# A change to a kernel

A Trainium2 kernel in raw Bass. Each change is traced through the code before it is run; then its result is given, and at the end why.

## The inputs

From the reference program:

~~~python
D_MODEL = 1024
BATCH = 1
SEQ = 512
DEPTH = 1
A_WIDTH = 256
A_GROUPS = 4
A_GDIM = A_WIDTH // A_GROUPS
CHUNK = 128
B_WIDTH = 256
POOL_WINDOWS = (2, 4, 8, 16)
B_GROUPS = len(POOL_WINDOWS)
B_GDIM = B_WIDTH // B_GROUPS
C_HEADS = 4
C_HEAD_DIM = 64
C_VDIM = 2 * C_HEAD_DIM
C_QK_WIDTH = C_HEADS * 2 * C_HEAD_DIM
C_V_WIDTH = C_HEADS * C_VDIM
Q_BLOCK = 128
N_BUCKETS = 32
MAX_EXACT = 16
MAX_DISTANCE = 128
IN_COLS = 2 * A_WIDTH + B_WIDTH + 2 * C_QK_WIDTH + C_V_WIDTH
N_BRANCH = 3
D_FF = 2816
CONV_WIDTH = 3
EPS = 1e-6
MEM_LEN = 256
A_HEADS = 8
A_HEAD_DIM = 64
A_WIDTH_2 = A_HEADS * A_HEAD_DIM
MOBA_BLOCK = 256
MOBA_TOPK = 3
G_HEADS = 4
G_WIDTH = D_MODEL - A_WIDTH_2
G_HEAD_V = G_WIDTH // G_HEADS
G_KEY_WIDTH = G_WIDTH // 2
G_HEAD_K = G_KEY_WIDTH // G_HEADS
G_GATE_RANK = 16
G_GATE_NORM = 16.0
G_CHUNK = 64
MIX_WIDTH = A_WIDTH_2 + G_WIDTH
IN_SPLITS = (A_WIDTH_2, A_WIDTH_2, A_WIDTH_2, G_KEY_WIDTH, G_KEY_WIDTH, G_WIDTH, G_GATE_RANK, G_WIDTH)
X_HEADS = 4
def setup_inputs(seed=0):
    out = dict(first_inputs(seed))
    for name, value in second_inputs(seed + 1).items():
        if name != "x":
            out[name + "_2"] = value
    return out
def setup_inputs(seed=0):
    import zlib
    import numpy as np
    out = dict(_drawn_inputs(seed))
    spreads = {}
    factors = {'b_gate': 8.0,
     'sgu_ln_g': 3.821,
     'sgu_ln_b': 8.0,
     'sgu_b': 2.968,
     'diff_lam': 6.582,
     'conv_b': 8.0,
     'b_gate_2': 2.76,
     'g_norm_2': 3.052,
     'norm_xattn_2': 8.0,
     'norm_mem_2': 7.251,
     'norm_mlp_2': 5.9}
    for name, (base, spread) in spreads.items():
        noise = np.random.default_rng([zlib.crc32(name.encode()), seed]).standard_normal(out[name].shape)
        drawn = base * np.exp(spread * noise) if base else spread * noise
        out[name] = jnp.asarray(drawn.astype(out[name].dtype))
    for name, factor in factors.items():
        out[name] = (out[name] * factor).astype(out[name].dtype)
    return out
~~~

## The kernel

This version passes the check below. Parts that the changes do not touch are left out, as marked.

~~~python
import math
import numpy as np
import concourse.bass as bass
from concourse import mybir
F32 = mybir.dt.float32
F32R = mybir.dt.float32r
U32 = mybir.dt.uint32
ALU = mybir.AluOpType
ACT = mybir.ActivationFunctionType
AX_X = mybir.AxisListType.X
P = 128
D = 1024
KT = D // P
T = 512
# ... lines 15 to 26 left out
LINE = 640
# ... lines 28 to 41 left out
M = 256
# ... lines 43 to 56 left out
CHUNK = 128
# ... lines 58 to 65 left out
    at = 0
# ... lines 67 to 74 left out
class Panel:
    def __init__(self, first, step=0, i=0):
# ... lines 77 to 79 left out
        row = first - UNITS1 if first >= P_END1 else first
# ... lines 81 to 84 left out
class Counted:
    def __init__(self, sem, before):
        self.sem, self.before = sem, before
    def at(self, n):
        return self.before + n
# ... lines 90 to 100 left out
        self.pair = PLAIN1 // 4 * (c == 0) + i
# ... lines 102 to 133 left out
class Up2:
    def __init__(self, u):
        self.index = P_FF2 + u
        self.slot = self.index % RING
        row = P_FF2 - UNITS1 + u
# ... lines 139 to 155 left out
        self.eng, self.sem, self.n, self.per, self.i = eng, sem, 0, 0, 0
# ... lines 157 to 177 left out
def semaphores(nc):
# ... lines 179 to 205 left out
    (s.pv_done, s.o_evac, s.gated, s.o_squared) = named(
        "pv_done o_evac gated o_squared")
    (s.ocol_done, s.omean_ready, s.opow_done) = named(
        "ocol_done omean_ready_rows_scaled opow_done")
# ... lines 210 to 237 left out
    (s.og_evac, s.og_squared, s.gcol_done, s.gmean_ready) = named(
        "og_evac og_squared gcol_done gmean_ready")
# ... lines 240 to 247 left out
    (s.xturned_ready, s.xpv_done, s.ox_hi, s.ox_ready) = named(
        "xturned_ready xpv_done ox_hi ox_ready")
    (s.acted2, s.act2_hi, s.act2_ready, s.final_scaled) = named(
# ... lines 251 to 257 stand in the diff
    s.load = named(" ".join(f"load{n}" for n in range(RING)))
    s.x_in = named(" ".join(f"x_raw_in{n}" for n in range(4)))
    uses = [uses_of1(h) for h in range(2)]
    sums = 2 * sum(GROUPS1) + 4 * CHUNKS1
    s.block_in1 = ([Counted(sem, 32) for sem in s.x_in],
                   [Counted(s.line_in, 32), Counted(s.lines_out, 32), Counted(s.first_in, 16), Counted(s.early_in, 64)])
    s.base_in1 = Counted(s.consts_in, 16), Counted(s.vec_in, 16)
    s.block_copied1, s.xn_ready = Counted(s.m_summed, KT), Counted(s.yab_written, 4)
    s.x_gained, s.xn_hi, s.xn_lo = Counted(s.m_hi, KT), Counted(s.m_hi, 2 * KT), Counted(s.m_ready, KT)
    s.combined1 = Counted(s.va_gelu, 1)
    s.summed1 = Counted(s.v_normed, 1)
    s.taken1 = Counted(s.ln_pow, 1)
    s.seeded1 = Counted(s.lam_exps, 1)
    s.gate_in, s.late_in = Counted(s.vec_in, 16 + 16 * uses[1]), Counted(s.consts_in, 16 + 16 * uses[0])
    s.base_in = Counted(s.consts_in, 32 + 16 * uses[0]), Counted(s.vec_in, 48 + 16 * uses[1])
    s.block_in = ([Counted(sem, 32 + 16 * uses[0]) for sem in s.x_in],
                  [Counted(sem, 16 * len(range(n, P_FF2 - UNITS1 + PLAIN2, RING))) for n, sem in enumerate(s.load)])
    s.added_in1 = named("added_in0 added_in1")
    s.added_in = [Counted(sem, 32 * n) for sem, n in zip(s.added_in1, uses)]
    s.block_copied, s.block_taken = Counted(s.tapped, FT1), Counted(s.conved, FT1)
    s.x_scaled, s.x_combined = Counted(s.gelued, FT1), Counted(s.acted, FT1)
    s.xs_hi, s.xs_ready = Counted(s.act_hi, FT1), Counted(s.act_ready, FT1)
    s.rectified = Counted(s.act_steps, 1)
    s.combined = Counted(s.va_gelu, 1 + FT1 // 2)
    s.summed = Counted(s.v_normed, 1 + sums)
    s.taken = Counted(s.ln_pow, 1 + 6 * CHUNKS1)
    s.seeded = Counted(s.lam_exps, 1 + CHUNKS1)
    s.x_turned = Counted(s.line_done, 1)
# ... lines 286 to 292 stand in the diff
def build(nc, dram, out):
    s = semaphores(nc)
    b = place(nc)
    scratch = nc.dram_tensor("bias_lines", (HEADS, P * LINE), F32).ap()
# ... lines 297 to 313 left out
KB = 1024
def place(nc):
    b = Names()
    base = (nc.sbuf_base + 31) // 32 * 32
    def at(name, offset, shape, dt=F32):
        return nc.alloc_sbuf_tensor_at(name, [P] + shape, dt, offset=base + int(offset))
    off = [112 * KB]
    def nxt(name, shape, dt=F32):
        start = off[0]
        off[0] += (4 * int(np.prod(shape)) + 31) // 32 * 32
        return at(name, start, shape, dt)
    b.x = nxt("x", [KT, T])
    b.hh = nxt("hh", [KT, T], F32R)
    b.hl = nxt("hl", [KT, T], F32R)
    b.stage = nxt("stage", [RING, D])
    b.wh = nxt("wh", [RING, D], F32R)
    b.wl = nxt("wl", [RING, D], F32R)
    b.rrow = nxt("rrow", [T])
    b.sumsq = nxt("sumsq", [T])
# ... lines 333 to 338 stand in the diff
    b.small = nxt("small", [96])
    b.mx = nxt("mx", [8])
    b.neg = nxt("neg", [8])
    b.sums = nxt("sums", [8])
    b.rec = nxt("rec", [8])
    b.turn = nxt("turn", [8])
    b.small2 = nxt("small2", [64])
    R = lambda kb: kb * KB
    b.qk = at("qk", R(0), [8, T])
    b.v = at("v", R(16), [TT, 512])
    b.qh = at("qh", R(24), [T], F32R)
    b.ql = at("ql", R(26), [T], F32R)
    b.kh = at("kh", R(28), [T], F32R)
# ... lines 352 to 370 left out
    b.poolw = at("poolw", R(74) + 4 * 4 * (T + 16), [2, 64])
    b.pool = at("pool", R(84), [2, T])
    b.onehot = at("onehot", R(96), [T])
# ... lines 374 to 380 stand in the diff
    b.ycl = at("ycl", R(24), [4, T], F32R)
    b.mh = at("mh", R(56), [8, T], F32R)
    b.ml = at("ml", R(72), [8, T], F32R)
# ... lines 384 to 413 left out
    b.gsq = at("gsq", 128 * KB, [4, T])
    parts = 128 * KB
    b.ke = at("ke", parts, [2, 2 * T])
    b.ee = at("ee", parts + 8 * KB, [2, 2 * T])
# ... lines 418 to 423 stand in the diff
    b.wgu = at("wgu", R(109), [256])
    b.yh2 = at("yh2", R(68), [KT, T], F32R)
    b.yl2 = at("yl2", R(84), [KT, T], F32R)
# ... lines 427 to 459 left out
    b.ps = nc.alloc_psum_tensor("ps", [P, 8, 512], F32)
    b.ident = b.consts[:, 0, :]
    b.ones = b.consts[:, 1, :]
# ... lines 463 to 465 left out
    b.expo = sm[:, 8:24]
    b.omean = sm[:, 24:40]
# ... lines 468 to 474 left out
    b.ln_rs = b.omean[:, 0:4]
    b.ln_var = b.omean[:, 4:8]
# ... lines 477 to 484 left out
    b.gmean = b.small2[:, 32:48]
# ... lines 486 to 531 left out
def f32(ap):
    return ap.bitcast(F32)
# ... lines 534 to 541 left out
    at = VEC[name]
    return b.vec[:, bass.ds(at + k, 1)] if not isinstance(k, int) else b.vec[:, at + k:at + k + 1]
def sync_program(nc, sp, s, b, dram, scratch, out):
# ... lines 545 to 577 left out
    def load_row(row, before):
        sp.wait_ge(s.lo_ready, before + 1)
        sp.dma_start(b.stage[:, row % RING, :], stream[row]).then_inc(s.load[row % RING], 16)
# ... lines 581 to 584 left out
    for row in range(P_UP // RING * RING, P_UP):
# ... lines 586 to 633 left out
    for row in range(start + RING, RING * lap):
# ... lines 635 to 639 left out
    for row in range(end // RING * RING, end + RING):
        load_row(row, row + UNITS1 - RING)
# ... lines 642 to 678 left out
    for t, sem, count in ((2, s.final_scaled, 1), (3, s.rows_scaled.sem, s.rows_scaled.at(1)),
                          (0, s.rows_scaled.sem, s.rows_scaled.at(2)), (1, s.final_scaled, 2)):
# ... lines 681 to 683 left out
def scalar_program(nc, act, s, b, dram, scratch, line_dram, out):
    A = nc.scalar.activation
    def AR(*args, **kw):
        act.wait_ge(s.vec_in, 16)
        return A(*args, **kw)
# ... lines 689 to 695 left out
    def x_parts(k, name, evac, sums=None):
# ... lines 697 to 700 left out
        AR(b.hh[:, k, :], b.x[:, k, :], ACT.Copy, scale=col(b, name, k)).then_inc(s.x_hi, 1)
    def x_square(k, half):
        AR(b.tmp[:, half, :], b.x[:, k, :], ACT.Square).then_inc(s.x_squared, 1)
    def row(n):
        act.wait_ge(s.row_done, n)
        A((b.rrow1 if n == 2 else b.rrow)[:], b.ps[:, 7, :], ACT.Copy).then_inc(s.row_ready, 1)
    act.wait_ge(s.steps, 1)
    A(b.mx[:, 0:1], b.expo[:, 0:1], ACT.Copy)
    half = D // 2
    act.wait_ge(s.first_in, 16)
    A(b.wh[:, 0, 0:half], b.stage[:, 0, 0:half], ACT.Copy).then_inc(s.first_hi, 1)
    act.wait_ge(s.load[0], 16)
    A(b.wh[:, 0, half:D], b.stage[:, 0, half:D], ACT.Copy).then_inc(s.hi_ready, 1)
    act.wait_ge(s.vec_in, 16)
# ... lines 715 to 724 left out
    for t in range(TT):
        act.wait_ge(s.x_in[t], 32)
        A(b.rows[:, t, :], b.rows[:, t, :], ACT.Square, scale=1.0 / 32,
          accum_out=b.sums[:, t:t + 1]).then_inc(s.x_squared, KT // TT)
    hi(Panel(P_U + RING))
    row(1)
# ... lines 731 to 757 left out
    def gate(g, half, dst, evac):
        act.wait_ge(s.evac, evac + 1)
        bias = b.half_bg[:, g:g + 1] if isinstance(g, int) else b.half_bg[:, bass.ds(g, 1)]
        AR(dst, b.tmp[:, half, :], ACT.Tanh, bias=bias, scale=0.5).then_inc(s.gated, 1)
# ... lines 762 to 766 left out
    with act.Fori(0, 4) as i:
        act.dma_start(b.bias[:], bias_tile(scratch, i)).then_inc(s.bias_in, 16)
        act.wait_ge(s.evac, E_K + 4)
        AR(b.qh[:], b.qk[:, i, :], ACT.Copy, scale=0.125).then_inc(s.qk_hi, 1)
        AR(b.kh[:], b.qk[:, 4 + i, :], ACT.Copy).then_inc(s.qk_hi, 1)
        act.wait_ge(s.evac, E_V + 4)
        AR(b.vh[:], b.v[:, :, bass.ds(P * i, P)], ACT.Copy).then_inc(s.v_hi, 1)
# ... lines 774 to 785 left out
                    act.wait_ge(s.turned, 4 * i + kb + 1)
                    w = (TT - kb) * P
                    A(b.th[:, turned_offset(kb):turned_offset(kb) + w], b.ps[:, 5 + kb % 2, 0:w],
                      ACT.Copy).then_inc(s.turned_hi, 1)
# ... lines 790 to 803 stand in the diff
        if u == 1:
            for k in range(4):
                act.wait_ge(s.yab_written, k + 1)
                A(b.yabh[:, k, :], b.yab[:, k, :], ACT.Copy).then_inc(s.yab_hi, 1)
        if 3 <= u < 7:
            h = u - 3
            act.wait_ge(s.o_normed, h + 1)
            A(b.ych[:, h, :], b.o[:, h, :], ACT.Copy, scale=b.subln).then_inc(s.yc_hi, 1)
    act.wait_ge(s.yab_ready, 4)
    act.wait_ge(s.yc_ready, 4)
    for i in range(2):
        for u in range(4):
            hi(Panel(P_PROJ + u + RING + RING * i))
            act.wait_ge(s.m_summed, 4 * i + u + 1)
            AR(b.mh[:, 4 * i + u, :], b.tmp[:, 0, :], ACT.Copy, scale=0.5).then_inc(s.m_hi, 1)
# ... lines 819 to 864 left out
    def tap1(j, a, waits):
        act.wait_ge(s.evac, waits)
        act.wait_ge(s.acted, j - j % 2)
        AR(b.cb[:, a, :], b.gb[:, a, :], ACT.Identity, bias=col(b, "conv_b", j),
           scale=col(b, "conv2", j)).then_inc(s.tapped, 1)
# ... lines 870 to 893 left out
    def gain_x(k):
        m, j = divmod(k, 2)
        tokens = lambda ap: ap.rearrange("p (h c) -> p h c", h=2)
        AR(b.xn[j][:, 0:2, m, :], tokens(b.x[:, k, :]), ACT.Copy,
           scale=col(b, "ffn_norm_g", k)).then_inc(s.x_gained.sem, 1)
# ... lines 899 to 906 left out
    def x11_parts():
        act.wait_ge(s.panel_done, Up1(PLAIN1 - 1).index + 1)
        act.wait_ge(s.xn_lo.sem, s.xn_lo.at(XN_LO.index("X11T") + 1))
        high, low = xn_parts(b, "X11")
        A(high, f32(b.x11h[:]), ACT.Copy).then_inc(s.xn_hi.sem, 1)
# ... lines 912 to 939 left out
    for c in range(CHUNKS1):
        for i in range(GROUPS1[c]):
# ... lines 942 to 945 left out
            pair = own.pair - 1 if i or c == 0 else None
# ... lines 947 to 989 left out
    def next_hi(k):
        AR(b.hh[:, k, :], b.x[:, k, :], ACT.Copy, scale=b.gg[:, k:k + 1]).then_inc(s.x_hi, 1)
    def next_squares(n, k):
        if n > 4:
            act.wait_ge(s.sums, 18 + n - 2)
        AR(b.sq1[:, n % 4, :] if n else b.sumsq[:], b.x[:, k, :], ACT.Square).then_inc(s.x_squared, 1)
        if n > 4:
            act.wait_ge(s.sums2, n - 2)
        AR(b.sq2[:, n % 4, :] if n else b.sum2[:], b.x[:, k, :], ACT.Square,
           scale=col(b, "final_norm_g", k)).then_inc(s.x_second, 1)
# ... lines 1000 to 1015 left out
def bias_tile(scratch, h):
    row = scratch[h, P - 1:P - 1 + (LINE - 1) * P]
# ... lines 1018 to 1021 left out
def vector_program(nc, dve, s, b):
    V = nc.vector
# ... lines 1024 to 1026 left out
    def lo(p):
        dve.wait_ge(s.hi_ready, p.index + 1)
        wh, wl = parts_of(b, p)
        if isinstance(p.index, int) and p.index == P_GLR:
            rest, stage = gate_rest(wh), gate_rest(b.stage[:, p.stage, :])
            V.tensor_tensor(rest, stage, f32(rest), ALU.subtract).then_inc(s.lo_ready, 1)
# ... lines 1033 to 1037 left out
    def x_rest(k, name, count):
        dve.wait_ge(s.x_hi, count)
        scale = b.gg[:, bass.ds(k, 1)] if name == "gg" else col(b, name, k)
# ... lines 1041 to 1050 left out
    V.memset(b.rrow[:], 0.0).then_inc(s.blank_set, 1)
# ... lines 1052 to 1093 left out
        ins = V.tensor_scalar(b.va[:, t, :], b.ps[:, 2 + t // 2, 256 * (t % 2):256 * (t % 2) + 256],
                              b.rs[:, t:t + 1], None, ALU.mult)
# ... lines 1096 to 1119 left out
    every, high, low = slice(0, P), slice(64, P), slice(0, 64)
# ... lines 1121 to 1124 left out
    for parts, src in ((low, b.s1), (high, b.s2)):
# ... lines 1126 to 1132 left out
    for parts, src in ((low, b.s1), (high, b.s2)):
# ... lines 1134 to 1171 left out
    def score_pair(i, qb, before, biases):
        w = P * (qb + 1)
        for c in range(2):
            n = 4 * c + qb
            dve.wait_ge(s.score_done, 8 * i + 8 * before + 2 * qb + c + 1)
            V.memset(b.turn[:, n:n + 1], 0.0)
            V.tensor_tensor_reduce(b.s[:, c, pairs_offset(qb):pairs_offset(qb + 1)],
                                   b.ps[:, 4 + 2 * (qb % 2) + c, 0:w], biases[c][:, (TT - 1 - qb) * P:T], 1.0, -3.0e38,
                                   ALU.add, ALU.max, b.mx[:, n:n + 1]).then_inc(s.scored, 1)
        dve.wait_ge(s.scored, 8 * i + 8 * before + 2 * qb + 2)
        V.tensor_scalar(b.neg[:, qb::TT], b.mx[:, qb::TT], -1.0, None, ALU.mult).then_inc(s.negated, 1)
    HEAD_STEPS = 1 + 4 + 2
    with dve.Fori(0, 4) as i:
# ... lines 1185 to 1223 left out
                    V.tensor_tensor(b.tl[:, at:at + w], b.ps[:, 5 + kb % 2, 0:w], f32(b.th[:, at:at + w]),
                                    ALU.subtract).then_inc(s.turned_ready, 1)
        dve.wait_ge(s.pv_done, i + 1)
# ... lines 1227 to 1238 stand in the diff
                                ALU.subtract).then_inc(s.yab_ready, 1)
        if 3 <= u < 7:
            h = u - 3
# ... lines 1242 to 1329 left out
    def normalise(name):
        x, tokens = xn_block(b, name), one if name in ("X11T", "X12") else two
# ... lines 1332 to 1405 left out
    def take1(c, n, j, tiles, tokens, bank, op):
# ... lines 1407 to 1409 left out
        V.tensor_tensor(b.x[:, tiles, tokens], b.x[:, tiles, tokens], sums, op).then_inc(s.taken1.sem, 1)
    one, two = slice(M, T), slice(0, M)
# ... lines 1412 to 1457 left out
    for c in range(CHUNKS1):
# ... lines 1459 to 1465 left out
        for i in range(GROUPS1[c]):
# ... lines 1467 to 1470 left out
            pair = own.pair - 1 if i or c == 0 else None
# ... lines 1472 to 1559 left out
def gpsimd_program(nc, pool, s, b, dram):
    G = nc.gpsimd
    G.memset(b.lines[0:HEADS, T:LINE], NEG).then_inc(s.lines_set, 1)
    def power(n):
        pool.wait_ge(s.mean_ready, n)
        G.tensor_tensor(b.rs, b.mean, b.expo[:, 0:4], ALU.pow).then_inc(s.pow_done, 1)
# ... lines 1566 to 1570 left out
    G.tensor_tensor(b.ln_rs, b.ln_var, b.expo[:, 0:4], ALU.pow).then_inc(s.ln_pow, 1)
    pool.wait_ge(s.omean_ready, 1)
    G.tensor_tensor(b.ors, b.omean, b.expo, ALU.pow).then_inc(s.opow_done, 1)
# ... lines 1574 to 1604 left out
    G.tensor_tensor(b.rsa, b.mean, b.expo[:, 0:4], ALU.pow).then_inc(s.pow_a, 1)
    pool.wait_ge(s.mean_b, 1)
    G.tensor_tensor(b.rs, b.mean, b.expo[:, 0:4], ALU.pow).then_inc(s.pow_done, 1)
    pool.wait_ge(s.mmean_ready, 1)
    G.tensor_tensor(b.mrs, b.mmean, b.expo[:, 0:MT], ALU.pow).then_inc(s.mpow_done, 1)
# ... lines 1610 to 1615 left out
    for n in range(2):
        pool.wait_ge(s.gmean_ready, n + 1)
        G.tensor_tensor(b.grs[:, 8 * n:8 * n + 8], b.gmean[:, 8 * n:8 * n + 8], b.expo[:, 0:8],
# ... lines 1619 to 1643 left out
    for n, part in enumerate((slice(2, 4), slice(0, 1), slice(1, 2))):
        pool.wait_ge(s.mean_ready, 6 + n)
        G.tensor_tensor(b.rs[:, part], b.mean[:, part], b.expo[:, part], ALU.pow).then_inc(s.pow_done, 1)
def tensor_program(nc, pe, s, b):
    MM = nc.tensor.matmul
    def three(out, wh, wl, xh, xl, start, stop):
        MM(out, wh, xh, start=start, stop=False, skip_group_check=True)
        MM(out, wh, xl, start=False, stop=False, skip_group_check=True)
        return MM(out, wl, xh, start=False, stop=stop, skip_group_check=True)
    def begin(p, e):
# ... lines 1654 to 1659 left out
    def features(p, e, slot, xh=None, xl=None, tiles=range(KT), last=KT, width=T, ready=None, between=None):
        xh, xl = (b.hh, b.hl) if xh is None else (xh, xl)
        begin(p, e)
        for n, k in enumerate(tiles):
            for step in (between or {}).get(n, ()):
                step()
            if ready:
                ready(k)
# ... lines 1668 to 1673 stand in the diff
            pe.wait_ge(s.row_ready, n - 1)
        for t in range(TT):
            ins = MM(b.ps[:, 7, t:t + 1], b.sumsq[:, P * t:P * t + P], b.ones[:, 0:1], start=True, stop=True)
        ins.then_inc(s.col_done, 2 if n == 2 else 1)
    def spread(out, r, n=TT):
# ... lines 1679 to 1681 left out
    def row(n):
# ... lines 1683 to 1686 left out
        spread(b.ps[:, 7, :], b.rs).then_inc(s.row_done, 1)
    def x_ready(base):
        return lambda k: pe.wait_ge(s.h_ready, base + k + 1)
    def blank(width):
        MM(b.ps[:, 5, 0:width], b.rrow[:, 0:P], b.rrow[:, 0:width], start=True, stop=True)
    pe.wait_ge(s.blank_set, 1)
# ... lines 1693 to 1695 left out
    MM(b.ps[0:HEADS, 4, :], b.tables[0:NB, :], b.onehot[0:NB, :], start=True, stop=True).then_inc(s.line_done, 1)
    pe.wait_ge(s.x_hi, 1)
    blank(M)
    for part in (range(0, 4), range(4, KT)):
        for u in range(2):
# ... lines 1701 to 1703 left out
            else:
                begin(p, None)
            for k in part:
# ... lines 1707 to 1709 left out
                ins = three(b.ps[:, u, :], wh, wl, b.hh[:, k, :], b.hl[:, k, :], k == 0, k == KT - 1)
            if k == KT - 1:
                ins.then_inc(s.panel_done, 1)
    for m in range(2):
# ... lines 1714 to 1716 left out
        begin(p, None)
        for k in range(4 * m, 4 * m + 4):
            if k == 6:
                row(1)
            wh, wl = w(p, 256 * (k - 4 * m), 256)
            for t in range(TT):
                tok = slice(P * t, P * t + P)
                ins = three(b.ps[:, 2 + t // 2, 256 * (t % 2):256 * (t % 2) + 256],
                            b.hh[:, k, tok], b.hl[:, k, tok], wh, wl, k == 0 and t % 2 == 0, k == KT - 1)
        ins.then_inc(s.panel_done, 1)
    for u in range(2):
        features(Panel(P_POOL + u), E_POOL + u, u)
    with pe.Fori(0, 2) as i:
        for u in range(RING):
            features(Panel(P_Q + u, RING, i), E_Q + u + RING * i, (E_Q + u) % 4)
# ... lines 1732 to 1734 left out
    for f in range(2):
        for c in range(TT):
            for g in range(2):
                ins = MM(b.ps[64 * g:64 * g + 64, 4 + f, P * c:P * c + P],
# ... lines 1739 to 1748 left out
    def tokens(first, e0, done, between={}):
        for m in range(4):
            p = Panel(first + m)
            begin(p, None)
            for t in range(TT):
# ... lines 1754 to 1757 left out
                for n in range(2):
                    k = 2 * m + n
                    wh, wl = w(p, 512 * n, 512)
                    tok = slice(P * t, P * t + P)
                    ins = three(b.ps[:, (e0 + t) % 4, :], b.hh[:, k, tok], b.hl[:, k, tok], wh, wl,
# ... lines 1763 to 1766 left out
    tokens(P_V, E_V, s.v_done)
    def score(i, qb):
# ... lines 1769 to 1771 left out
        tok = slice(P * qb, P * qb + P)
        for n, (q, k) in enumerate(((b.qh, b.kh), (b.qh, b.kl), (b.ql, b.kh))):
            for c in range(2):
                part = slice(64 * c, 64 * c + 64)
                ins = MM(b.ps[:, 4 + 2 * (qb % 2) + c, 0:width], q[part, tok], k[part, 0:width], start=n == 0,
# ... lines 1777 to 1779 left out
    def turn(n, kb, c=0):
# ... lines 1781 to 1789 left out
    def values(n, pair, bank):
        pe.wait_ge(s.v_ready, pair + 1)
        for kb in range(TT):
            pe.wait_ge(s.turned_ready, 4 * n + kb + 1)
            at, width = turned_offset(kb), (TT - kb) * P
            ins = three(b.ps[:, bank, kb * P:T], b.vh[:, kb, :], b.vl[:, kb, :], b.th[:, at:at + width],
                        b.tl[:, at:at + width], kb == 0, kb == TT - 1)
        ins.then_inc(s.pv_done, 1)
    with pe.Fori(0, 4) as i:
        def sc(n):
            return lambda: score(i, n)
        def tn(kb):
            return lambda: turn(i, kb)
        between = {1: {4: [sc(2), sc(3)]},
                   3: {3: [tn(0), tn(1)], 5: [tn(2)], 6: [tn(3)]}}
        for u in range(4):
            features(Panel(P_GATE + u, RING, i), E_GATE + u + RING * i, (E_GATE + u) % 4, between=between.get(u))
            if u == 0:
                pe.wait_ge(s.qk_ready, i + 1)
                pe.wait_ge(s.yab_written, 4)
                score(i, 0)
                score(i, 1)
        values(i, i, 4)
    for u in range(8):
        p = Panel(P_GATE + 16 + u)
        def head_row(h):
            pe.wait_ge(s.opow_done, 1)
            spread(b.ps[:, 4 + h, :], b.ors[:, 4 * h:4 * h + 4]).then_inc(s.orow_done, 1)
        features(p, E_GATE + 16 + u, (E_GATE + 16 + u) % 4,
# ... lines 1819 to 1828 stand in the diff
    for i in range(2):
        for u in range(4):
            p = Panel(P_PROJ + u + RING * i)
            begin(p, None)
            n = 0
            for r, (xh, xl, ks) in enumerate(((b.yabh, b.yabl, (0, 1)), (b.yabh, b.yabl, (2, 3)),
# ... lines 1835 to 1841 left out
                for k in ks:
                    wh, wl = w(p, P * n)
                    ins = three(b.ps[:, 4 * (u % 2) + r, :], wh, wl, xh[:, k, :], xl[:, k, :], k == ks[0],
# ... lines 1845 to 1847 left out
    def four_chunks(p0, e0, xh, xl, ready, between):
        for half in range(2):
            for u in range(4):
                p = Panel(p0 + u)
                if half == 0:
                    begin(p, e0 + u)
                if (half, u) in between:
                    between[half, u]()
                for k in range(4 * half, 4 * half + 4):
# ... lines 1857 to 1861 left out
                    ins = three(b.ps[:, (e0 + u) % 4, :], wh, wl, xh[:, k, :], xl[:, k, :], k == 0, k == KT - 1)
                if half:
                    ins.then_inc(s.panel_done, 1)
    def second_chunks(p0, e0, xh, xl):
        for u in range(4, 8):
            features(Panel(p0 + u), e0 + u, (e0 + u) % 4, xh=xh, xl=xl)
    four_chunks(P_WOUT, E_WOUT, b.mh, b.ml, lambda k: pe.wait_ge(s.m_ready, k + 1), {})
    second_chunks(P_WOUT, E_WOUT, b.mh, b.ml)
    def up1(v):
# ... lines 1871 to 1873 left out
        for k in range(KT):
            if v == 0:
                pe.wait_ge(s.h_ready, 8 + k + 1)
            if v == 0 and k == KT - 1:
                column_sums(2, 18)
            if v == 1 and k == 2:
                row(2)
            ins = three(b.ps[:, v % 4, :], b.wh[:, p.slot, P * k:P * k + P], b.wl[:, p.slot, P * k:P * k + P],
                        b.hh[:, k, :], b.hl[:, k, :], k == 0, k == KT - 1)
        ins.then_inc(s.panel_done, 1)
    def block1(c, i, product, opens=False):
# ... lines 1885 to 1894 left out
        high, low = xn_parts(b, name)
        for m in range(PAIRS2):
            for n in range(2):
                at = M * m + P * n
                ins = three(b.ps[:, bank, M * n:M * n + M], b.wh[:, p.slot, at:at + P], b.wl[:, p.slot, at:at + P],
                            high[:, m, :], low[:, m, :], opens and m == 0 and n == 0, m == PAIRS2 - 1)
        ins.then_inc(s.panel_done, 1)
    def unit1(c, j, opens=False):
        p = Unit1(c, j)
        pe.wait_ge(s.lo_ready, p.index + 1)
        for m in p.pairs:
            if j < P6A:
                pe.wait_ge(s.act_ready, FIRST1[c] + 2 * m + 1 + j % 2)
            for n in range(4):
                at = T * (m % 2) + P * n
                ins = three(b.ps[:, PRODUCT_BANK[j] + n // 2, M * (n % 2):M * (n % 2) + M],
# ... lines 1911 to 1916 left out
    for c in range(CHUNKS1):
# ... lines 1918 to 1953 left out
        pe.wait_ge(s.taken1.sem, s.taken1.at(6 * c + 2))
        unit1(c, Q3A)
        unit1(c, Q3B)
# ... lines 1957 to 1963 stand in the diff
    return v, v[:, :, 0:size], v[:, :, size:2 * size]
def block2_scalar(nc, act, s, b, dram, scratch, A, AR, hi, row, x_parts, x_square, residual_loop, exp_pair):
    hi(Panel(P_QA + RING))
# ... lines 1967 to 1972 left out
    row(3)
# ... lines 1974 to 1978 left out
    for t in range(MT):
        A(b.mem_rows[:, t, :], b.mem_rows[:, t, :], ACT.Square, scale=1.0 / 32,
          accum_out=b.sums[:, t:t + 1]).then_inc(s.mem_sq, 1)
    act.wait_ge(s.mem_scaled, 1)
# ... lines 1983 to 1990 left out
    def pair_parts(i):
# ... lines 1992 to 1995 left out
        AR(b.qh[:], b.qk[:, i, :], ACT.Copy, scale=0.125).then_inc(s.qk_hi, 1)
        AR(b.kh[:], b.qk[:, 4 + i, :], ACT.Copy).then_inc(s.qk_hi, 1)
    def pair_body(i, last):
# ... lines 1999 to 2012 left out
        AR(b.vh[:], b.v[:, :, bass.ds(P * i, P)] if last is False else b.v[:, :, P * i:P * i + P],
# ... lines 2014 to 2021 left out
        act.wait_ge(s.silued, i + 1)
        act.wait_ge(s.evac, 4 * i + E_PAIRS + 2)
        AR(b.tmp[:, 0, :], b.rg[:, i, :], ACT.Tanh, scale=0.5).then_inc(s.gated, 1)
# ... lines 2025 to 2043 left out
    A(b.la[:], b.la[:], ACT.Exp, scale=-1.0).then_inc(s.act_steps, 1)
    act.wait_ge(s.act_steps, 1)
    A(b.la[:], b.la[:], ACT.Ln, bias=b.ones[:, 0:1]).then_inc(s.soft_ready, 1)
    hi(Panel(P_VG + RING))
    act.wait_ge(s.o_evac, 12)
# ... lines 2049 to 2052 left out
    A(b.ebl, run[:, CHUNK - 1::CHUNK], ACT.Exp, scale=1.0 / 16).then_inc(s.last_exped, 1)
    hi(Panel(P_VG + 1 + RING))
    act.wait_ge(s.kd_shift, 1)
    A(b.diag[:], b.diag[:], ACT.Exp, scale=1.0 / 16).then_inc(s.kd_exped, 1)
    hi(Panel(P_VG + 2 + RING))
    act.wait_ge(s.rs_ready, 1)
    for t in range(TT):
# ... lines 2060 to 2063 left out
        A(b.vg[:, t, :], b.ps[:, (E_VG + t) % 4, :], ACT.Copy, scale=b.rs[:, t:t + 1]).then_inc(s.evac, 1)
    A(b.qb[:].rearrange("p r t -> p (r t)"), run, ACT.Exp, scale=1.0 / 16).then_inc(s.b_exped, 1)
# ... lines 2066 to 2068 left out
    def memory_values(m):
        hi(Panel(P_XV + m + RING))
        if m % 4 == 3:
            act.wait_ge(s.mpow_done, 1)
            for t in range(MT):
                A(b.vx[:, t, 512 * (m // 4):512 * (m // 4) + 512], b.ps[:, (E_XV + 2 * (m // 4) + t) % 4, :],
                  ACT.Copy, scale=b.mrs[:, t:t + 1]).then_inc(s.evac, 1)
    for n, size in enumerate(LEVELS):
        act.wait_ge(s.shifted, n + 1)
        _, first, second = level_views(b.ee[:, n % 2, :], size)
        A(second, second, ACT.Exp, scale=1.0 / 16).then_inc(s.level_exped, 1)
        A(first, first, ACT.Exp, scale=-1.0 / 16).then_inc(s.level_exped, 1)
        if n:
            memory_values(n - 1)
    for m in (6, 7):
        memory_values(m)
# ... lines 2085 to 2090 stand in the diff
    residual_loop(P_WOUT2, E_WOUT2, "norm_xattn", 3)
    def key_parts(h):
        if h:
# ... lines 2094 to 2101 left out
    def xq(j):
# ... lines 2103 to 2105 left out
        A(b.qxh[:, j % 2, :], b.tmp[:, j % 2, :], ACT.Copy, scale=XSCALE).then_inc(s.xq_hi, 1)
# ... lines 2107 to 2124 left out
    for j in range(8):
# ... lines 2126 to 2135 left out
        if j == 0:
            row(4)
# ... lines 2138 to 2161 left out
    def square(u):
# ... lines 2163 to 2165 left out
        to = b.mix[:, 2 * (u % 2):2 * (u % 2) + 2, :]
        A(to, b.ps[:, (E_FF2 + u) % 4, :].rearrange("p (h c) -> p h c", h=2), ACT.Relu).then_inc(s.evac, 1)
        act.wait_ge(s.evac, E_FF2 + u + 1)
        A(to, to, ACT.Square).then_inc(s.acted2, 1)
# ... lines 2170 to 2184 left out
    def scale_x(k):
        m, j = divmod(k, 2)
        tokens = lambda ap: ap.rearrange("p (h c) -> p h c", h=2)
        AR(b.xn[j][:, 0:2, m, :], tokens(b.x[:, k, :]), ACT.Copy,
           scale=col(b, "norm_mlp", k)).then_inc(s.x_scaled.sem, 1)
# ... lines 2190 to 2212 left out
    def block_square(n, quarter, at):
        A(b.block[:, at, :, :], b.block[:, at, :, :], ACT.Square).then_inc(s.acted2, 1)
# ... lines 2215 to 2307 left out
    def y_square(n, t, part, to):
        at = 2 * (n % 4)
        if n >= 4:
            act.wait_ge(s.y_squared.sem, s.y_squared.at(n - 3))
        A(b.mix[:, at:at + 2, :], b.y[:, t, part].rearrange("p (h c) -> p h c", c=M), ACT.Square, scale=1.0 / 32,
          accum_out=b.sums[:, to:to + 1]).then_inc(s.y_squared.sem, 1)
    def row_scale(t):
        A(b.scaled[:, t, :], b.scaled[:, t, :], ACT.Copy, scale=b.rs[:, t:t + 1]).then_inc(s.rows_scaled.sem, 1)
# ... lines 2316 to 2334 left out
def block2_vector(nc, dve, s, b, st, lo, evac_row, mean, x_rest, x_sum, residual_loop, score_pair):
    V = nc.vector
# ... lines 2337 to 2365 left out
    for u in range(8):
# ... lines 2367 to 2372 left out
        if u == 3:
            dve.wait_ge(s.mem_in, 16)
            g = b.vec[:, VEC["norm_mem"]:VEC["norm_mem"] + KT]
            V.tensor_tensor(b.mem[:], b.mem[:], g.unsqueeze(2).to_broadcast([P, KT, M]),
                            ALU.mult).then_inc(s.mem_scaled, 1)
        if u == 5:
            dve.wait_ge(s.mem_hi, 1)
            dve.wait_ge(s.mem_scaled, 1)
            V.tensor_tensor(b.meml[:], b.mem[:], f32(b.memh[:]), ALU.subtract).then_inc(s.mem_ready, 1)
            dve.wait_ge(s.mpow_done, 1)
    V.tensor_scalar(b.half_gn, col(b, "g_norm", 0), 0.5, None, ALU.mult).then_inc(s.silued, 1)
# ... lines 2384 to 2388 left out
    def pair_body(i, last):
# ... lines 2390 to 2403 left out
        def out(c):
            dve.wait_ge(s.pv_done, 2 * i + 4 + c + 1)
            part = slice(64 * c, 64 * c + 64)
            V.tensor_copy(b.oa[part, i, :], b.ps[part, 7 if c else 4, :]).then_inc(s.o_evac, 1)
# ... lines 2408 to 2444 left out
        V.scalar_tensor_tensor(b.rg[:, i, :], b.tmp[:, 0, :], 1.0, b.rg[:, i, :], ALU.add,
                               ALU.mult).then_inc(s.silued, 1)
# ... lines 2447 to 2492 left out
    def decayed_keys():
        dve.wait_ge(s.kd_exped, 1)
        V.tensor_tensor(kd, kd, k, ALU.mult).then_inc(s.kd_ready, 1)
        dve.wait_ge(s.silued, 5)
# ... lines 2497 to 2573 left out
            take(n)
        if n < len(LEVELS) - 1:
            lo(Panel(P_XV + n - 1 + RING))
    take(len(LEVELS))
# ... lines 2578 to 2588 stand in the diff
            dve.wait_ge(s.grow_done, h + 1)
            dve.wait_ge(s.og_evac, 4)
            V.tensor_tensor(b.og[:, h, :], b.og[:, h, :], b.ps[:, GROW_BANK[h], :], ALU.mult).then_inc(s.og_normed, 1)
# ... lines 2592 to 2612 left out
    def maxima(h):
        for half in range(2):
# ... lines 2615 to 2617 left out
            st.mark(V.tensor_reduce(b.mx[:, 2 * half:2 * half + 2],
                                    b.ps[:, 4 + half, :].rearrange("p (a m) -> p a m", a=2), AX_X, ALU.max))
        st.wait()
        V.tensor_scalar(b.neg[:, 0:4], b.mx[:, 0:4], -1.0, None, ALU.mult).then_inc(s.xneg, 1)
# ... lines 2622 to 2847 left out
    def last_take(t):
# ... lines 2849 to 2851 left out
        weigh(slice(t, t + 1), left).then_inc(s.weighted.sem, 1)
    def row_mean(t):
        dve.wait_ge(s.y_squared.sem, s.y_squared.at(7 + t))
# ... lines 2855 to 2868 left out
    dve.wait_ge(s.y_squared.sem, s.y_squared.at(6))
    V.scalar_tensor_tensor(b.mean[:, early], b.sums[:, early], 1e-6, b.sums[:, 6:8], ALU.add,
                           ALU.add).then_inc(s.mean_ready, 1)
    last_take(0)
    row_scale(2, 5, 3)
    row_mean(0)
# ... lines 2875 to 2881 stand in the diff
        pe.wait_ge(s.pow_a, 1)
        spread(b.ps[:, 6, :], b.rsa).then_inc(s.rowa_done, 1)
    def memory_row():
        pe.wait_ge(s.mpow_done, 1)
        spread(b.ps[:, 5, 0:M], b.mrs, MT).then_inc(s.mrow_done, 1)
    def second_columns():
        pe.wait_ge(s.sums2, 9)
        pe.wait_ge(s.row_ready, 2)
        for t in range(TT):
            MM(b.ps[:, 7, 4 + t:5 + t], b.sum2[:, P * t:P * t + P], b.ones[:, 0:1], start=True, stop=True)
        column_sums(3, 27)
    pe.wait_ge(s.taken1.sem, s.taken1.at(6 * CHUNKS1 - 2))
    for half in (LATER, SOONER):
        for u in range(2):
            p = Panel(P_QA + u)
            if half is LATER:
                begin(p, None)
            for k in half:
# ... lines 2900 to 2902 left out
                ins = three(b.ps[:, (E_QA + u) % 4, :], wh, wl, b.hh[:, k, :], b.hl[:, k, :], k == LATER[0],
# ... lines 2904 to 2906 left out
    for u in range(2, 8):
        if u in (2, 4):
            pe.wait_ge(s.taken1.sem, s.taken1.at(6 * CHUNKS1))
        features(Panel(P_QA + u), E_QA + u if u > 4 else None, 4 if u == 4 else (E_QA + u) % 4,
                 between={3: {3: [second_columns]}, 4: {3: [norm_rows]},
                          7: {4: [memory_row]}}.get(u))
    tokens(P_VA2, E_VA2, s.v_done)
# ... lines 2914 to 2916 left out
    def pair_body(i):
        def sc(n):
            return lambda: score(4 + i, n)
        def tn(c, kb):
            return lambda: turn(4 + 2 * i + c, kb, c)
        def start():
            pe.wait_ge(s.qk_ready, i + 5)
            pe.wait_ge(s.o_evac, 2 * i + 3)
        def first_values():
            values(4 + 2 * i, 4 + i, 4)
        def second_pair():
            pe.wait_ge(s.o_evac, 2 * i + 4)
            score(4 + i, 1)
        def all_scored():
            pe.wait_ge(s.scored, 8 * i + 40)
        def second_values():
            pe.wait_ge(s.o_evac, 2 * i + 4)
# ... lines 2934 to 2938 left out
        for u in range(4):
            moving = {} if u < 2 else {"xh": b.memh, "xl": b.meml, "width": M}
            features(Panel(P_PAIRS + u, RING, i), E_PAIRS + u + RING * i, (E_PAIRS + u) % 4,
# ... lines 2942 to 2954 left out
    def logits():
# ... lines 2956 to 2958 left out
        pe.wait_ge(s.o_evac, 12)
# ... lines 2960 to 2964 left out
    tokens(P_VG, E_VG, s.v_done, between={(0, 1): logits})
    pe.wait_ge(s.qk_product, 1)
    pe.wait_ge(s.b_ready, 2)
    for h in range(4):
        part = slice(64 * (h % 2), 64 * (h % 2) + 64)
        MM(b.ps[:, 4 + h, :], b.ones[part, :], b.tmp[part, h // 2, :], start=True, stop=True).then_inc(s.level_done, 1)
    def xv(m):
# ... lines 2972 to 2974 left out
        for t in range(MT):
# ... lines 2976 to 2978 left out
            for n in range(2):
                k = 2 * (m % 4) + n
                wh, wl = w(p, 512 * n, 512)
                tok = slice(P * t, P * t + P)
                ins = three(b.ps[:, e % 4, :], b.memh[:, k, tok], b.meml[:, k, tok], wh, wl, k == 0, k == KT - 1)
# ... lines 2984 to 2993 left out
    for r in range(2):
        for c in range(NC - 1):
            for a in range(2):
                head = 2 * r + a
                ins = MM(b.ps[64 * a:64 * a + 64, 4 + r, P * c:P * c + P], b.kdt[:, r, c, 64 * a:64 * a + 64],
                         b.vg[:, c, P * head:P * head + P], start=True, stop=True, skip_group_check=True)
        ins.then_inc(s.updates_done, 1)
    for level in range(1, len(LEVELS) + 1):
# ... lines 3002 to 3006 left out
        if LEVELS[level - 1] == 1:
            for r in range(2):
                for a in range(2):
                    part = slice(64 * a, 64 * a + 64)
                    ins = MM(b.ps[:, 6 + a, M * r:M * r + M], b.ones[part, :], b.ke[part, level % 2, M * r:M * r + M],
# ... lines 3012 to 3015 left out
        for c in range(2 * TT):
            for a in range(2):
                part = slice(64 * a, 64 * a + 64)
                ins = MM(b.ps[:, (6 if level % 2 else 4) + a, 64 * c:64 * c + 64],
# ... lines 3020 to 3025 left out
    def from_states(r):
        for c in range(1, NC):
            tok = slice(CHUNK * c, CHUNK * c + CHUNK)
            for a in range(2):
                part = slice(64 * a, 64 * a + 64)
                MM(b.ps[:, 4 + 2 * r + a, tok], b.states[part, r, c, :], b.qb[part, r, tok], start=c == 1,
                   stop=False, skip_group_check=True)
    def within(h):
        for t in range(TT):
            tok = slice(P * t, P * t + P)
            ins = MM(b.ps[:, 4 + h, tok], b.vg[:, t, P * h:P * h + P], b.a[:, h // 2, t, h % 2, :], start=False,
                     stop=t == TT - 1, skip_group_check=True)
        ins.then_inc(s.og_done, 1)
    def gated_columns(n):
        if n == 0:
            pe.wait_ge(s.og_evac, 1)
# ... lines 3042 to 3051 stand in the diff
        pe.wait_ge(s.og_evac, 4)
        for h in HEAD_PAIRS[n]:
            if GROW_BANK[h] == 5:
                pe.wait_ge(s.gmean_ready, 2)
            spread(b.ps[:, GROW_BANK[h], :], b.grs[:, 4 * h:4 * h + 4]).then_inc(s.grow_done, 1)
    def mix(u, ks, first, last):
        p = Panel(P_WOUT2 + u)
        if first:
            begin(p, E_WOUT2 + u)
        for k in ks:
# ... lines 3062 to 3065 left out
            ins = three(b.ps[:, (E_WOUT2 + u) % 4, :], wh, wl, yh, yl, k == 0, k == KT - 1)
# ... lines 3067 to 3091 left out
    def xscores(h):
# ... lines 3093 to 3096 left out
        for qb in range(TT):
            tok = slice(P * qb, P * qb + P)
            for d in range(2):
                ins = three(b.ps[:, 4 + qb // 2, M * (qb % 2):M * (qb % 2) + M], b.qxh[:, d, tok], b.qxl[:, d, tok],
# ... lines 3101 to 3110 left out
    def xvalues(h):
        pe.wait_ge(s.xturned_ready, 2 * h + 2)
        pe.wait_ge(s.xv_ready, h + 1)
        for d in range(2):
            for mt in range(MT):
                ins = three(b.ps[:, 6 + d, :], b.vxh[:, mt, P * d:P * d + P], b.vxl[:, mt, P * d:P * d + P],
# ... lines 3117 to 3158 left out
    def x_block(product, m):
        high, low, j, h = {P1: (xh, xl, 0, 1), P2: (xh, xl, 1, 1), R4: (xh, xl, 1, 0), Q5: (sh, sl, 0, 0),
                           P7: (sh, sl, 0, 1), P6: (sh, sl, 1, 0), Q3: (sh, sl, 1, 1)}[product]
        return high[:, m, j, h, :], low[:, m, j, h, :]
    def block(c, g, product, opens=False):
# ... lines 3164 to 3168 left out
        for m in range(PAIRS2):
            high, low = x_block(product, m)
# ... lines 3171 to 3175 left out
    def part(p, m, t, first, last):
        j = p.j
        tok = slice(P * t, P * t + P)
# ... lines 3179 to 3354 left out
~~~

## The check

Each version is built for the chip and then run in the instruction-level simulator with its race detector on. The run must end, and the outputs must be finite and agree with the reference within bounds. A version can fail by a data race, a semaphore race, a deadlock, NaN or inf, wrong values, a read of memory that it has not written, or a refusal by the build. The simulator fills memory that was never written with NaN and refuses most reads of bytes that still belong to an earlier tile. The race detector takes semaphore waits and drains, with what follows from them, as order. Queue order serves between TensorE's matmuls and transposes, except in the row-tile case below; on another engine it does not order a compute instruction's write after an earlier compute instruction's read, whatever the distance. It also counts as data races, when nothing orders them, two engines on one PSUM bank and 32-partition quadrant, reads included; two matmuls from different row tiles of one tiling mode into one bank and quadrant; and two Pool instructions in which different Q7 cores both read or both write the same 16 partitions, the cores being counted from each operand's start partition. A wait on an engine's compute instruction covers its earlier compute instructions. Most reads of SBUF or PSUM bytes last written under another tensor's name are refused, padding included.

## Change 1, to the kernel above

~~~diff
--- before.py
+++ after.py
@@ -251,7 +251,7 @@
         "acted2 act2_hi act2_ready final_scaled")
     s.first_in, s.first_hi = named("first_in first_hi")
     (s.mem_scaled, s.silued, s.blank_set) = named(
-        "mem_scaled silued blank_set_half_ready_y_squared")
+        "mem_scaled silued blank_set_half_ready_o_rest_og_rest_y_squared")
     s.a_cleared, s.ke_cleared, s.q_scaled, s.qk_product = named("a_cleared ke_cleared q_scaled qk_product")
     (s.xk_hi, s.xk_ready, s.xv_hi, s.xv_ready) = named(
         "xk_hi xk_ready xv_hi xv_ready")
@@ -286,7 +286,8 @@
     s.x_copied = Counted(s.line_copied, 1)
     s.grow_in = Counted(s.early_in, 64 + 16 * uses[1])
     s.half_ready = Counted(s.blank_set, 1)
-    s.y_squared = Counted(s.blank_set, 2)
+    s.o_rest, s.og_rest = Counted(s.blank_set, 2), Counted(s.blank_set, 6)
+    s.y_squared = Counted(s.blank_set, 10)
     s.rows_scaled = Counted(s.omean_ready, 1)
     s.weighted = Counted(s.ws_masked, 1)
     return s
@@ -333,6 +334,7 @@
     b.tmp = nxt("tmp", [2, T])
     b.diag = nxt("diag", [2, T])
     b.consts = nxt("consts", [2, P])
+    b.one = at("one", off[0] - 4 * P, [P], F32R)
     b.vec = nxt("vec", [NVEC])
     b.half_bg = nxt("half_bg", [24])
     b.gg = nxt("gg", [8])
@@ -374,7 +376,9 @@
     b.tables = at("tables", R(98), [HEADS])
     b.rows = at("rows", R(36), [TT, D])
     b.gatec = at("gatec", R(36), [8, T])
-    b.osq = at("osq", R(52), [2, T])
+    b.osq = at("osq", R(0), [4, T])
+    b.osqh = at("osqh", R(16), [4, T], F32R)
+    b.osql = at("osql", R(24), [4, T], F32R)
     b.yabh = at("yabh", R(0), [4, T], F32R)
     b.yabl = at("yabl", R(8), [4, T], F32R)
     b.ych = at("ych", R(16), [4, T], F32R)
@@ -418,6 +422,8 @@
     b.states = at("states", parts + 16 * KB, [2, NC, P])
     b.qb = at("qb", parts + 24 * KB, [2, T])
     b.kdt = at("kdt", parts + 28 * KB, [2, TT, P])
+    b.gsqh = at("gsqh", parts + 8 * KB, [4, T], F32R)
+    b.gsql = at("gsql", parts + 28 * KB, [4, T], F32R)
     b.og = at("og", R(36), [4, T])
     b.vx = at("vx", R(44), [MT, D])
     b.glr = at("glr", R(52), [T])
@@ -790,14 +796,14 @@
         act.wait_ge(s.scored, 8 * i + 8)
         act.wait_ge(s.score_done, 8 * i + 8)
         act.wait_ge(s.pv_done, i + 1)
-    def square_head(h):
-        act.wait_ge(s.o_evac, h + 1)
-        if h >= 2:
-            act.wait_ge(s.ocol_done, h - 1)
-        A(b.osq[:, h % 2, :], b.o[:, h, :], ACT.Square).then_inc(s.o_squared, 1)
     act.wait_ge(s.pv_done, 4)
-    for h in range(4):
-        square_head(h)
+    for pair in range(2):
+        for h in (2 * pair, 2 * pair + 1):
+            act.wait_ge(s.o_evac, h + 1)
+            A(b.osq[:, h, :], b.o[:, h, :], ACT.Square).then_inc(s.o_squared, 1)
+        for h in (2 * pair, 2 * pair + 1):
+            act.wait_ge(s.o_squared, 2 * pair + h + 1)
+            AR(b.osqh[:, h, :], b.osq[:, h, :], ACT.Copy).then_inc(s.o_squared, 1)
     for u in range(8):
         hi(Panel(P_GATE + 16 + u + RING))
         gate(16 + u, u % 2, b.gatec[:, u, :], E_GATE + 16 + u)
@@ -1227,12 +1233,15 @@
         V.tensor_copy(b.o[:, i, :], b.ps[:, 4, :]).then_inc(s.o_evac, 1)
         dve.wait_ge(s.gated, 4 * i + 4)
     st.leave(4)
+    for h in range(4):
+        dve.wait_ge(s.o_squared, 2 * (h // 2) + h + 3)
+        V.tensor_tensor(b.osql[:, h, :], b.osq[:, h, :], f32(b.osqh[:, h, :]), ALU.subtract).then_inc(s.o_rest.sem, 1)
     for u in range(8):
         gate(Panel(P_GATE + 16 + u), 16 + u, u % 2, (E_GATE + 16 + u) % 4)
         lo(Panel(P_GATE + 16 + u + RING))
         if u == 1:
             dve.wait_ge(s.ocol_done, 4)
-            V.tensor_scalar(b.omean, b.ps[:, 7, 0:16], 1.0 / P, 1e-5, ALU.mult, ALU.add).then_inc(s.omean_ready, 1)
+            V.tensor_scalar(b.omean, b.ps[:, 7, 0:32:2], 1.0 / P, 1e-5, ALU.mult, ALU.add).then_inc(s.omean_ready, 1)
             for k in range(4):
                 dve.wait_ge(s.yab_hi, k + 1)
                 V.tensor_tensor(b.yabl[:, k, :], b.yab[:, k, :], f32(b.yabh[:, k, :]),
@@ -1668,6 +1677,10 @@
             wh, wl = w(p, P * n)
             ins = three(b.ps[:, slot, 0:width], wh, wl, xh[:, k, 0:width], xl[:, k, 0:width], k == 0, k == last - 1)
         ins.then_inc(s.panel_done, 1)
+    def token_sums(out, high, rest, t):
+        tok = slice(P * t, P * t + P)
+        MM(out, high[:, tok], b.one[:, 0:2], start=True, stop=False)
+        return MM(out, rest[:, tok], b.one[:, 0:2], start=False, stop=True)
     def column_sums(n, sums):
         pe.wait_ge(s.sums, sums)
         if n > 1:
@@ -1819,10 +1832,9 @@
                  between={5: [lambda: head_row(u - 3)]} if 3 <= u < 7 else None)
         if u < 2:
             for h in (2 * u, 2 * u + 1):
-                pe.wait_ge(s.o_squared, h + 1)
+                pe.wait_ge(s.o_rest.sem, s.o_rest.at(h + 1))
                 for t in range(TT):
-                    ins = MM(b.ps[:, 7, 4 * h + t:4 * h + t + 1], b.osq[:, h % 2, P * t:P * t + P],
-                             b.ones[:, 0:1], start=True, stop=True)
+                    ins = token_sums(b.ps[:, 7, 8 * h + 2 * t:8 * h + 2 * t + 2], b.osqh[:, h, :], b.osql[:, h, :], t)
                 ins.then_inc(s.ocol_done, 1)
     pe.wait_ge(s.yab_ready, 4)
     pe.wait_ge(s.yc_ready, 4)
@@ -1957,7 +1969,7 @@
         pe.wait_ge(s.taken1.sem, s.taken1.at(6 * c + 3))
         unit1(c, R4A)
         unit1(c, R4B)
-    block2_tensor(nc, pe, s, b, MM, three, begin, w, features, column_sums, row, spread, x_ready, tokens, score, turn,
+    block2_tensor(nc, pe, s, b, MM, three, begin, w, features, token_sums, column_sums, row, spread, x_ready, tokens, score, turn,
                   values, four_chunks, second_chunks)
 def level_views(ap, size):
     v = ap.rearrange("p (n w) -> p n w", w=2 * size)
@@ -2085,6 +2097,8 @@
     for h in range(4):
         act.wait_ge(s.og_done, h + 1)
         A(b.gsq[:, h, :], b.ps[:, 4 + h, :], ACT.Square).then_inc(s.og_squared, 1)
+        act.wait_ge(s.og_squared, 2 * h + 1)
+        AR(b.gsqh[:, h, :], b.gsq[:, h, :], ACT.Copy).then_inc(s.og_squared, 1)
     for h in range(4):
         act.wait_ge(s.og_normed, h + 1)
         A(b.yh2[:, 4 + h, :], b.og[:, h, :], ACT.Copy, scale=b.half_gn).then_inc(s.y_hi, 1)
@@ -2578,11 +2592,13 @@
     for m in (5, 6, 7):
         lo(Panel(P_XV + m + RING))
     for h in range(4):
-        dve.wait_ge(s.og_squared, h + 1)
+        dve.wait_ge(s.og_squared, 2 * h + 1)
         V.tensor_tensor(b.og[:, h, :], b.ps[:, 4 + h, :], b.rg[:, h, :], ALU.mult).then_inc(s.og_evac, 1)
+        dve.wait_ge(s.og_squared, 2 * h + 2)
+        V.tensor_tensor(b.gsql[:, h, :], b.gsq[:, h, :], f32(b.gsqh[:, h, :]), ALU.subtract).then_inc(s.og_rest.sem, 1)
     for n in range(2):
         dve.wait_ge(s.gcol_done, 2 * n + 2)
-        V.tensor_scalar(b.gmean[:, 8 * n:8 * n + 8], b.ps[:, 4 + n, 8 * n:8 * n + 8], 1.0 / P, 1e-6, ALU.mult,
+        V.tensor_scalar(b.gmean[:, 8 * n:8 * n + 8], b.ps[:, 4 + n, 16 * n:16 * n + 16:2], 1.0 / P, 1e-6, ALU.mult,
                         ALU.add).then_inc(s.gmean_ready, 1)
     for heads in HEAD_PAIRS:
         for h in heads:
@@ -2875,7 +2891,7 @@
     last_take(1)
     row_mean(1)
     row_scale(1, 7, 5)
-def block2_tensor(nc, pe, s, b, MM, three, begin, w, features, column_sums, row, spread, x_ready, tokens, score, turn,
+def block2_tensor(nc, pe, s, b, MM, three, begin, w, features, token_sums, column_sums, row, spread, x_ready, tokens, score, turn,
                   values, four_chunks, second_chunks):
     def norm_rows():
         row(3)
@@ -3042,10 +3058,9 @@
         else:
             pe.wait_ge(s.og_evac, 2)
         for h in HEAD_PAIRS[n]:
-            pe.wait_ge(s.og_squared, h + 1)
+            pe.wait_ge(s.og_rest.sem, s.og_rest.at(h + 1))
             for t in range(TT):
-                ins = MM(b.ps[:, 4 + n, 4 * h + t:4 * h + t + 1], b.gsq[:, h, P * t:P * t + P], b.ones[:, 0:1],
-                         start=True, stop=True)
+                ins = token_sums(b.ps[:, 4 + n, 8 * h + 2 * t:8 * h + 2 * t + 2], b.gsqh[:, h, :], b.gsql[:, h, :], t)
             ins.then_inc(s.gcol_done, 1)
     def gated_rows(n):
         pe.wait_ge(s.gpow_done, n + 1)
~~~

### Trace

1. The hunks in order:
- `blank_set` gets a longer name. `o_rest` is `Counted(s.blank_set, 2)`, `og_rest` starts at 6, and `y_squared` moves from 2 to 10.
- `b.one` is a new F32R tensor placed at `off[0] - 4 * P`, just after `consts`.
- `osq` moves from R(52) `[2, T]` to R(0) `[4, T]`. `osqh` goes to R(16) and `osql` to R(24).
- `gsqh` goes to 136 KB and `gsql` to 156 KB, both `[4, T]` F32R.
- Scalar: squares of `b.o` in pairs, then rounded copies, all on `o_squared`. The old `ocol_done` wait is gone.
- Vector: four subtractions into `osql`, and `omean` reads columns `0:32:2` of bank 7.
- Tensor: `token_sums` uses two matmuls on `b.one[:, 0:2]`. Block 1 writes bank 7 and waits on `o_rest`. The signature of `block2_tensor` and its call both gain the function.
- Block 2 scalar: a rounded copy after each `gsq`. Vector: `gsql` per head, and `gmean` reads with step 2. Tensor: `gated_columns` waits on `og_rest` and writes banks 4 and 5.

2. The shared semaphore. `blank_set` is raised once by the `rrow` memset and once for `half_ready`, since the old `y_squared` base was 2. Four `o_rest` increments lead to 6 and four `og_rest` increments to 10. The new base of 10 matches `16 -> y_squared.at(6)`. The arithmetic agrees.

3. Block 1 counts on `o_squared`. Pair 0: the squares give 1 and 2. The copy of h=0 waits for `0 + 0 + 1` = 1 and gives 3; the copy of h=1 waits for 2 and gives 4. Pair 1: the squares give 5 and 6, and the copies wait for 5 and 6 and give 7 and 8. Vector waits for `2 * (h // 2) + h + 3`, which is 3, 4, 7, 8. Each value is exactly the count after that head's copy. Nothing is unreachable.

4. The removed `ocol_done` wait protected the reuse of `osq[:, h % 2]`. Each head now has its own row of `osq`, so there is no reuse for it to guard.

5. Overlays in block 1. `osq` covers 0–8 KB, where `qk` was. `osqh` covers 16–24 KB, the whole of `v`. `osql` covers 24–32 KB, from `qh` on. `act.wait_ge(s.pv_done, 4)` stands before the squares, and the fourth value product follows all score matmuls. Is `yabh` at R(0) written over `osq` while Vector still reads it? The write at `u == 1` follows `gate(...)` with `act.wait_ge(s.evac, evac + 1)`. That evacuation is Vector's, issued after the four subtractions, and a wait on it covers them. `ych` at R(16) and `ycl` at R(24) come after `o_normed`, which depends on `opow_done` and so on `ocol_done` 4. By then the matmuls have read `osqh` and `osql`.

6. Bank 7 columns. Head h and tile t use `8 * h + 2 * t`, two wide: 0–1 first, 14–15 for h=1, t=3, and 30–31 last. `0:32:2` picks 16 values for the 16 columns of `omean`. Each pair is opened with `start=True` and finished by the very next matmul. The Trainium skill's PSUM page states that a first matmul clears the bank's written bits and leaves the data alone, so finished columns keep their sums.

7. Who writes `b.one`? `nxt("consts", [2, P])` takes 2 × 128 × 4 = 1024 bytes, already a multiple of 32. `off[0] - 4 * P` is therefore 512 bytes below its end, exactly the bytes of `b.consts[:, 1, :]`, which is `b.ones`. The numeric contents would be ones. The tensor, however, is a separate allocation made by `nc.alloc_sbuf_tensor_at` under the name "one", not a view like `b.ones = b.consts[:, 1, :]`.

8. Does any line write it under that name? `b.one` is introduced by this diff, and its only uses are the two reads in `token_sums`. Unchanged lines, the unprinted ones included, cannot name a tensor that did not exist. The bytes are therefore last written under "consts". The check refuses most reads of bytes last written under another tensor's name. The first `token_sums` for h=0, t=0 makes that read with `b.one[:, 0:2]`, on every schedule. No line closes this suspicion.

9. Could the build refuse `b.one` earlier, as an F32R operand with no rounding producer? The Trainium skill does not say that such a check exists, so this stays only a possibility.

10. Block 2 counts. Per head, `gsq` brings `og_squared` to 2h+1 and the copy to 2h+2. Vector waits for 1, 2, then 3, 4, up to 7, 8. Banks: Scalar squares bank 4+h before Vector reads it, because of the 2h+1 wait. For pair 0, columns 0–15 of bank 4 are read by `0:16:2`; for pair 1, columns 16–31 of bank 5 by `16:32:2`. Tensor waits for `og_evac` 1 or 2 before writing them. These agree.

11. Space of `gsql`. `x` fills 112–128 KB, `hh` 128–144, `hl` 144–160, and `stage` starts at 160 KB. `kdt` is 2 × 4 × 128 × 4 = 4 KB, so it ends at 160. `gsql` is 4 × 512 × 4 = 8 KB from 156, so it ends at 164. Heads 2 and 3 land on 160–164 KB, which is `stage[:, 0, :]`.

12. Is that slot idle? SP issues a refill once `lo_ready` passes. Vector's loop `for m in (5, 6, 7): lo(Panel(P_XV + m + RING))` stands directly before these writes, and no wait on a stage DMA separates them. The refill of slot 0 holds later weights. The DMA write and the `gsql` write can race. This is a second real fault, later in the program.

13. `gsqh` covers 136–144 KB, exactly `ee`. Scalar writes it after `og_done`, and the matmuls behind that depend on the finished levels. No printed reader of `ee` comes later.

14. Weighing. The read of `b.one` in block 1 is certain and comes well before the `gsql` overlap in block 2. The overlap would give a race. The forecast is a refused read of bytes belonging to another tensor, at the first `token_sums`.

Verdict before the run: it reads memory that it has not written, or goes out of bounds (chance of passing: 4 in 100).

### Result

The version read memory that it had not written, or went out of bounds.

~~~text
RuntimeError: Attempt to read data for sbuf tensor one_60 (id: 17) accessed memory that's potentially conflicting with
  - consts_59 (line 320, 
~~~

## Trying a fix

Steps 7 and 8: `one_60` lies on the upper half of `consts_59`, and nothing writes `b.one`; the message is cut after line 320. A written tensor is needed. Step 12: `gsql`, 156 to 164 KB, enters `stage`, so it moves too.

~~~diff
--- before.py
+++ after.py
@@ -335,5 +335,5 @@
     b.diag = nxt("diag", [2, T])
     b.consts = nxt("consts", [2, P])
-    b.one = at("one", off[0] - 4 * P, [P], F32R)
+    b.one = nxt("one", [8], F32R)
     b.vec = nxt("vec", [NVEC])
     b.half_bg = nxt("half_bg", [24])
@@ -424,5 +424,5 @@
     b.kdt = at("kdt", parts + 28 * KB, [2, TT, P])
     b.gsqh = at("gsqh", parts + 8 * KB, [4, T], F32R)
-    b.gsql = at("gsql", parts + 28 * KB, [4, T], F32R)
+    b.gsql = at("gsql", parts + 24 * KB, [4, T], F32R)
     b.og = at("og", R(36), [4, T])
     b.vx = at("vx", R(44), [MT, D])
@@ -798,4 +798,6 @@
         act.wait_ge(s.pv_done, i + 1)
     act.wait_ge(s.pv_done, 4)
+    act.wait_ge(s.consts_in, 16)
+    A(b.one[:, 0:2], b.ones[:, 0:2], ACT.Copy)
     for pair in range(2):
         for h in (2 * pair, 2 * pair + 1):
@@ -2596,5 +2598,5 @@
         V.tensor_tensor(b.og[:, h, :], b.ps[:, 4 + h, :], b.rg[:, h, :], ALU.mult).then_inc(s.og_evac, 1)
         dve.wait_ge(s.og_squared, 2 * h + 2)
-        V.tensor_tensor(b.gsql[:, h, :], b.gsq[:, h, :], f32(b.gsqh[:, h, :]), ALU.subtract).then_inc(s.og_rest.sem, 1)
+        V.tensor_tensor(b.gsql[:, (h + 2) % 4, :], b.gsq[:, h, :], f32(b.gsqh[:, h, :]), ALU.subtract).then_inc(s.og_rest.sem, 1)
     for n in range(2):
         dve.wait_ge(s.gcol_done, 2 * n + 2)
@@ -3061,5 +3063,5 @@
             pe.wait_ge(s.og_rest.sem, s.og_rest.at(h + 1))
             for t in range(TT):
-                ins = token_sums(b.ps[:, 4 + n, 8 * h + 2 * t:8 * h + 2 * t + 2], b.gsqh[:, h, :], b.gsql[:, h, :], t)
+                ins = token_sums(b.ps[:, 4 + n, 8 * h + 2 * t:8 * h + 2 * t + 2], b.gsqh[:, h, :], b.gsql[:, (h + 2) % 4, :], t)
             ins.then_inc(s.gcol_done, 1)
     def gated_rows(n):
~~~

The copy into `b.one` precedes the squares, so the `o_rest` wait orders it before `token_sums`. `gsql` now ends at 160 KB: heads 0 and 1 take dead `kdt`, heads 2 and 3 take `qb` after `from_states(1)`. The 32 new bytes may exceed the unprinted space total, and left-out tensors or readers may still use 152 to 160 KB. Both seem less likely than a pass. Chance of passing: 76 in 100.

The patched version passed the check.

The run confirms that an own, written `one` ends the refused read and that 32 more bytes fit; the patched version was not run on a chip. The patch cures the fault and keeps the change. The added `consts_in` wait may be redundant, which rests on left-out lines. That `qb` is dead when heads 2 and 3 are written was a guess at them too. No run tested the `gsql` move alone, so it is not proven needed.

## Why change 1 failed

The deciding rule is the check's own: most reads of bytes last written under another tensor's name are refused, and the read of `b.one` was one of them. Before the change the sums read `b.ones`, a view of `consts` itself, so the name that was read was the name that had been written.

For this fault only the checker objects. The bytes already hold the ones that `b.ones` supplies to other matmuls, and 1.0 is expected to survive an F32R reading (not run on a chip). The patch's `one` gives the sums the same ones from bytes of its own, so that part of the patch answers the check and should not change the values.

The trace in hindsight. The forecast before the first run was right, and steps 7 and 8 decided it. Step 1's "just after `consts`" is wrong if it means the address: only the line that makes `b.one` stands after `consts`, and by step 7 its bytes are the upper half of `consts`.

The result settles step 9's doubt: the build went through, and the read was refused. Step 2's `half_ready` increment, step 10's head pairs, step 12's refill of slot 0 and step 13's order behind `og_done` rest partly on left-out lines.

The second suspicion recounts correctly: 156 + 8 = 164 KB, while `stage` starts at 160. That it races was not run. The patched version does not have this overlap, since `gsql` now starts at 152 KB and ends at 160.

To carry over. When a change places a new tensor over existing bytes, to get another dtype or for any other purpose, look for an instruction that writes those bytes under the new name before the first read, because equal contents do not satisfy this check.
